# A change to a kernel

A Trainium2 kernel in raw Bass. Each change is traced through the code before it is run; then its result is given, and at the end why.

## The inputs

From the reference program:

~~~python
D_MODEL = 1024
BATCH = 1
SEQ = 512
DEPTH = 2
DEC_BATCH = 8
DEC_SEQ = 1
PAST_LEN = 256
PAGE_SIZE = 128
GROUP_W = D_MODEL // 4
HEAD_DIM = 64
N_HEADS_A = GROUP_W // HEAD_DIM
N_KV_HEADS = N_HEADS_A
N_IDX_HEADS = 8
IDX_DIM = 32
TOPK_MAX = 256
Q_BLOCK = 128
ROPE_THETA = 500000.0
B_W = GROUP_W
B_CONV = 3
C_W = GROUP_W
C_CONV = 31
D_HEAD_DIM = 64
D_HEADS = GROUP_W // D_HEAD_DIM
D_W = D_HEADS * D_HEAD_DIM
D_GROUPS = 2
D_STATE = 128
D_CONV = 4
D_XBC = D_W + 2 * D_GROUPS * D_STATE
SSD_CHUNK = 128
A_W = N_HEADS_A * HEAD_DIM
KV_W = N_KV_HEADS * HEAD_DIM
MIX_W = A_W + B_W + C_W + D_W
IN_SIZES = (A_W, KV_W, KV_W, N_IDX_HEADS * IDX_DIM, IDX_DIM, N_IDX_HEADS, B_W, B_W, B_W, 2 * C_W, D_W, D_XBC, D_HEADS)
IN_W = sum(IN_SIZES)
D_FF = -(-8 * D_MODEL // (3 * 256)) * 256
RMS_EPS = 1e-6
LN_EPS = 1e-5
kernel_name = 'hybrid_dsa_conv_ssd_decoder_step'
~~~

The reference program's inputs, by name, type and shape:

~~~text
x_prompt: float32 [1, 512, 1024]
x_sample: float32 [8, 1, 1024]
cache_k: float32 [2, 20, 128, 4, 64]
cache_v: float32 [2, 20, 128, 4, 64]
cache_kidx: float32 [2, 20, 128, 32]
page_table: int32 [8, 2]
state_bconv: float32 [2, 8, 2, 256]
state_cconv: float32 [2, 8, 30, 256]
state_dconv: float32 [2, 8, 3, 768]
state_ssm: float32 [2, 8, 4, 64, 128]
w_in: float32 [2, 1024, 3372]
w_out: float32 [2, 1024, 1024]
g_pre_mix: float32 [2, 1024]
g_post_mix: float32 [2, 1024]
g_pre_ffn: float32 [2, 1024]
g_post_ffn: float32 [2, 1024]
bconv_w: float32 [2, 3, 256]
cconv_w: float32 [2, 31, 256]
cconv_b: float32 [2, 256]
cln_g: float32 [2, 256]
cln_b: float32 [2, 256]
dconv_w: float32 [2, 4, 768]
dconv_b: float32 [2, 768]
dt_bias: float32 [2, 4]
a_log: float32 [2, 4]
d_skip: float32 [2, 4]
d_norm: float32 [2, 256]
ffn_gate: float32 [2, 1024, 2816]
ffn_up: float32 [2, 1024, 2816]
ffn_down: float32 [2, 2816, 1024]
~~~

## The kernel

This version passes the check below. Parts that the changes do not touch are left out, as marked.

~~~python
from contextlib import ExitStack
import numpy as np
import concourse.bass as bass
from concourse import mybir
F32 = mybir.dt.float32
F32R = mybir.dt.float32r
I32 = mybir.dt.int32
ALU = mybir.AluOpType
ACT = mybir.ActivationFunctionType
AX = mybir.AxisListType
P = 128
D_MODEL, SEQ, DEPTH, NS, PAST, PAGE = 1024, 512, 2, 8, 256, 128
HEADS, HD, IH, ID = 4, 64, 8, 32
TOPK_PROMPT, TOPK_SAMPLE = 128, 64
THETA = 500000.0
B_CONV, C_CONV, D_CONV = 3, 31, 4
D_FF = 2816
N_STATE = 128
W = 256
T = SEQ + NS
HALF = T // 2
KC = D_MODEL // P
FFC = D_FF // P
# ... lines 24 to 32 left out
ROWS_A = [("g_pre_mix", 8), ("g_post_mix", 8), ("g_pre_ffn", 8), ("g_post_ffn", 8), ("bconv_w", 6),
          ("cconv_w", 62), ("cconv_b", 2), ("cln_g", 2), ("cln_b", 2), ("d_norm", 2)]
ROWS_B = [("dconv_w", 24), ("dconv_b", 6)]
AT = {}
for _rows, _base in ((ROWS_A, 0), (ROWS_B, sum(n for _, n in ROWS_A))):
    for _name, _n in _rows:
        AT[_name] = _base
        _base += _n
NA_ROWS, NB_ROWS = sum(n for _, n in ROWS_A), sum(n for _, n in ROWS_B)
CONST = {}
# ... lines 43 to 75 left out
    a, _ = CONST["eps"]
    c[:, a], c[:, a + 1] = RMS_EPS, LN_EPS
    return c
def hybrid_decoder(nc, d, out):
# ... lines 80 to 90 left out
    def sem(name):
        sems.append(ctx.enter_context(nc.semaphore(name)))
        return sems[-1]
    with ctx:
# ... lines 95 to 99 left out
        all_par = sb("all_par", [P, DEPTH, NA_ROWS + NB_ROWS])
        par = sb("par", [P, 1, NA_ROWS + NB_ROWS])
        small = sb("small", [P, 64])
        pages = sb("pages", [1, 2 * NS], I32)
# ... lines 104 to 106 left out
        ctx_b = sb("ctx_b", [P, 2, NS, B_CONV])
        ctx_c = sb("ctx_c", [P, 2, NS, C_CONV])
        ctx_d = sb("ctx_d", [P, 6, NS, D_CONV])
# ... lines 110 to 116 left out
        u_hi, u_lo = over("u_hi", "u", 0, [P, KC, T]), over("u_lo", "side", 0, [P, KC, T])
        hid_hi, hid_lo = over("hid_hi", "hid", 0, [P, FFC, T]), over("hid_lo", "arena", 0, [P, FFC, T])
        y_lo = [over(f"y_lo{k}", *(("hid", (12 + k) * T) if k < 6 else ("ya", (k - 6) * T)), [P, 1, T]) for k in range(KC)]
# ... lines 120 to 125 left out
        PS = ctx.enter_context(nc.psum_tensor("PS", [P, 8, 512], F32))
        def view(t, at, *dims):
            n = int(np.prod(dims))
            v = t[:, at:at + n]
            names = "abcd"[:len(dims)]
            if len(dims) == 1:
                return v
            return v.rearrange(f"p ({' '.join(names)}) -> p {' '.join(names)}",
                               **{k: m for k, m in zip(names[:-1], dims[:-1])})
# ... lines 135 to 137 left out
        def pcol(name, i):
            return par[:, 0, AT[name] + i:AT[name] + i + 1]
        ident, ones = const("ident"), const("ones")
        feat = view(hid, 0, 18, T)
        BX, GB, GC, GA, GG, ZG, XBC = 0, 2, 4, 6, 8, 10, 12
# ... lines 143 to 155 left out
        squares = view(arena, 3744, KC, T)
        rows_of = [[view(arena, 4096 + (2 * l + q) * P, P) for q in range(2)] for l in range(DEPTH)]
        rows_cc, rows_cb, rows_cd = view(arena, 8160, 2, W), view(arena, 8672, W), view(arena, 8928, 3 * W)
        h_t = view(arena, 2048, HEADS, HD)
        read_c = view(arena, 0, HEADS, SEQ)
        decay = view(arena, 3744, 4 * QT, P)
        ecs = view(arena, 5792, HEADS, SEQ)
        xb_tok = view(arena, 7840, QT, 2 * W)
        xw = view(arena, 9888, QT, W)
        scaled = view(arena, 0, KC, T)
# ... lines 166 to 171 stand in the diff
        dt_rows = view(side, 3120, 2, HEADS, HD)[0:NS]
        temp = view(side, 4096, 4, T)
        ki_cache = view(side, 6176, 2 * NS, ID)
        prod_i = view(side, 6688, 512)
# ... lines 176 to 191 left out
        pool_tmp = [arena[:, 10928:11440], sb("pool_tmp", [P, SEQ])[:, :]]
# ... lines 193 to 205 left out
        def pair(i):
            return PS[:, 2 * i:2 * i + 2, 0:HALF]
        def bank(i):
            return PS[:, i, :]
        def halves(ap):
            return ap.rearrange("p (h n) -> p h n", h=2)
        def row(t, l):
            return t[bass.ds(l, 1)]
        const_in, rows_in, sample_in = sem("const_in"), sem("rows_in"), sem("sample_in")
        params_in, params_turned = sem("params_in"), sem("params_turned")
# ... lines 216 to 228 stand in the diff
                        at = 0
                        for name, n in rows:
                            src = d[name][l:l + 1]
                            src = src.rearrange("o (c p) -> (o c) p", p=P) if src.ndim == 2 else \
                                src.rearrange("o t (c p) -> (o t c) p", p=P)
                            sp.dma_start(tile[at:at + n, :], src).then_inc(params_in, 16)
                            at += n
                sp.wait_ge(sample_in, 32)
# ... lines 237 to 268 stand in the diff
        tails_stored, ssm_in = sem("tails_stored"), sem("ssm_in")
# ... lines 270 to 277 left out
        m_scaled_ready, m_hi_ready, m_lo_ready = sem("m_scaled_ready"), sem("m_hi_ready"), sem("m_lo_ready")
# ... lines 279 to 285 stand in the diff
        feat_summed, feat_ready = sem("feat_summed"), sem("feat_ready")
        dec_pe, dec_dve, dec_max, dec_exp, dec_out = (sem("dec_pe"), sem("dec_dve"), sem("dec_max"), sem("dec_exp"),
# ... lines 288 to 293 left out
        vec, pool_step, conv_c_done, conv_c_started = sem("vec"), sem("pool_step"), sem("conv_c_done"), sem("conv_c_started")
        conv_d_done, conv_d_act, segments, dec_rows = (sem("conv_d_done"), sem("conv_d_act"), sem("segments"),
# ... lines 296 to 300 left out
        decd_pe, decd_dve, decd_act = sem("decd_pe"), sem("decd_dve"), sem("decd_act")
        glu_act, gate_in, tails_turned, tails_ready = (sem("glu_act"), sem("gate_in"), sem("tails_turned"),
                                                       sem("tails_ready"))
        ssm_done = sem("ssm_done")
        cln_pe, cln_act, cln_dve = sem("cln_pe"), sem("cln_act"), sem("cln_dve")
        dn_pe, dn_act, dn_dve = sem("dn_pe"), sem("dn_act"), sem("dn_dve")
        b_done = sem("b_done")
        out_summed, out_ready = sem("out_summed"), sem("out_ready")
        raw_in = [sem(f"raw_in{i}") for i in range(4)]
        part_hi, part_lo = sem("part_hi"), sem("part_lo")
        u_scaled, u_hi_ready, u_lo_ready = sem("u_scaled"), sem("u_hi_ready"), sem("u_lo_ready")
        gate_summed, up_summed, gate_ready = sem("gate_summed"), sem("up_summed"), sem("gate_ready")
        hidden_made, hidden_hi, hidden_lo = sem("hidden_made"), sem("hidden_hi"), sem("hidden_lo")
        y_hi_ready, y_lo_ready = sem("y_hi_ready"), sem("y_lo_ready")
        down_part, down_ready = sem("down_part"), sem("down_ready")
# ... lines 316 to 318 left out
        GU0 = KC
        DN0 = GU0 + 2 * FFC
        DOWN_PARTS = [(0, 6), (6, 6), (12, 5), (17, 5)]
        feat_tiles = []
        for s in FEAT_SLABS:
            for c in range(2):
                feat_tiles.append((s, c))
# ... lines 326 to 331 stand in the diff
            with nc.Block() as block:
                @block.sync
                def _(sp):
                    l = layer
                    def slab(n, w):
                        if n >= 2:
                            sp.wait_ge(slab_lo, n - 1)
                        sp.dma_start(slab_raw[n % 2][:, :, 0:w], cols("w_in", n * W, w)).then_inc(slab_in[n % 2], 16)
# ... lines 340 to 378 left out
                    def gate_up(j, col):
                        src = row(d["ffn_up" if j % 2 else "ffn_gate"], l)\
                            .rearrange("o (k p) n -> p (o k) n", p=P)[:, :, bass.ds(col, P)]
                        sp.dma_start(raw[j], src).then_inc(raw_in[j], 16)
                    with sp.Fori(0, FFC // 2) as i:
                        for j in range(4):
                            sp.wait_ge(part_lo, i * 4 + (GU0 + j - 3))
                            gate_up(j, i * (2 * P) + (j // 2) * P)
                    def down(q, col):
                        k, n = DOWN_PARTS[q]
                        src = row(d["ffn_down"], l).rearrange("o (k p) n -> p (o k) n", p=P)[:, k:k + n, bass.ds(col, P)]
                        sp.dma_start(raw[q][:, 0:n, :], src).then_inc(raw_in[q], 16)
                    with sp.Fori(0, KC) as m:
                        for q in range(4):
                            sp.wait_ge(part_lo, m * 4 + (DN0 + q - 3))
# ... lines 394 to 417 stand in the diff
                        if s == 2:
                            pe.wait_ge(root_ready, 1)
                            pe.wait_ge(states_in, 64)
                            per = 4 * (C_CONV - 1)
# ... lines 422 to 437 left out
                        for t in range(QT + 1):
                            m = P if t < QT else NS
                            to = bank(2 + g % 6)[0:m, 0:w]
# ... lines 441 to 592 left out
                    for c in range(QT):
                        to = bank(6 + c % 2)
# ... lines 595 to 600 left out
                    for c in range(QT):
# ... lines 602 to 614 left out
                        for h in range(HEADS):
                            r = HD * (h % 2)
                            to = bank(2 + h // 2)[r:r + HD, c * P:(c + 1) * P]
                            last = pe.matmul(to, xb_tok[:, c, h * HD:(h + 1) * HD], decay[:, h * QT + c, :],
                                             start=True, stop=(c == 0))
# ... lines 620 to 626 stand in the diff
                                for h in range(2):
                                    last = pe.matmul(pair(0)[:, h, :], ones, feat[:, GG + k, h * HALF:(h + 1) * HALF],
                                                     start=(k == 0), stop=(k == 1))
                            last.then_inc(cln_pe, 1)
                    pe.wait_ge(cln_act, 2)
                    for k in range(2):
                        for h in range(2):
                            last = pe.matmul(pair(0)[:, h, :], ones, temp[:, k, h * HALF:(h + 1) * HALF],
# ... lines 635 to 641 left out
                    for q in range(4):
                        last = pe.transpose(bank(4)[0:NS, q * P:(q + 1) * P], dc[:, 2 + q, SEQ:T], ident)
                    last.then_inc(decd_pe, 1)
                    pe.wait_ge(decd_dve, 1)
                    for b in range(NS):
                        if b >= 2:
# ... lines 648 to 697 stand in the diff
                        if s == 4:
# ... lines 699 to 701 left out
                        act.copy(tw_hi[s % 2][:, :, 0:w], slab_raw[s % 2][:, :, 0:w]).then_inc(slab_hi, 1)
                    slab_upper(0)
                    root_of(0, pair(0), 1.0 / D_MODEL, 0)
                    for k in range(KC):
                        act.wait_ge(m_scaled_ready, k + 1)
                        act.copy(u_hi[:, k, :], m_scaled[:, k, :]).then_inc(m_hi_ready, 1)
# ... lines 708 to 710 left out
                    for s in range(N_TOK):
                        w = W if s < 4 else ID + IH
                        for t in range(QT + 1):
                            act.wait_ge(tok_summed, g + 1)
                            if t < QT:
                                to = (tok_q, tok_k, tok_v, tok_qi, kiw)[s][:, t, :]
                            else:
                                to = tok8[:, s * W:s * W + w]
# ... lines 719 to 830 left out
                    for c in range(2):
                        act.activation(feat[:, GG + c, :], feat[:, GG + c, :], ACT.Silu, bias=pcol("cln_b", c))\
                           .then_inc(cln_act, 1)
                    act.wait_ge(tails_stored, layer * (16 * N_TAILS) + 16 * N_TAILS)
                    act.wait_ge(cln_act, 5)
                    y_upper(4, feat[:, GG:GG + 2, :])
                    act.wait_ge(dn_dve, 1)
                    for c in range(2):
                        act.activation(temp[:, 2 + c, :], feat[:, ZG + c, :], ACT.Square).then_inc(dn_act, 1)
                    act.wait_ge(dn_pe, 1)
                    act.activation(halves(root[:, :]), pair(1), ACT.Sqrt, bias=const("eps")[:, 0:1], scale=1.0 / W)\
                       .then_inc(dn_act, 1)
                    act.wait_ge(dn_dve, 3)
                    y_upper(6, feat[:, ZG:ZG + 2, :])
# ... lines 845 to 852 stand in the diff
                        act.activation(squares[:, k, :], x[:, k, :], ACT.Square).then_inc(squares_ready, 1)
                    root_of(2, pair(1), 1.0 / D_MODEL, 0)
                    for k in range(KC):
                        act.wait_ge(u_scaled, k + 1)
                        act.copy(u_hi[:, k, :], scaled[:, k, :]).then_inc(u_hi_ready, 1)
                    act.wait_ge(stored, layer * (16 * N_SSM) + 16 * N_SSM)
                    def hidden_tile(i, c, next_n):
                        for q, summed in ((0, gate_summed), (1, up_summed)):
                            part = GU0 + 2 * c + q + 2
                            upper(part, summed, i * 2 + (c + 1), i * 16 + 16 * (part // 4 + 1), next_n)
                            if q == 0:
                                act.activation(halves(hid_gate[:, c, :]), pair(2 * c), ACT.Silu).then_inc(gate_ready, 1)
                        act.wait_ge(hidden_made, i * 2 + (c + 1))
                        act.copy(hid_hi[:, bass.ds(i * 2 + c, 1), :], hid_f[:, c:c + 1, :]).then_inc(hidden_hi, 1)
# ... lines 867 to 872 left out
                    def down_tile(i, c, parts):
                        for q in parts:
                            part = DN0 + 4 * c + q + 2
# ... lines 876 to 878 left out
                        act.copy(u[:, bass.ds(i * 2 + c, 1), :].rearrange("p o (h n) -> p (o h) n", h=2), pair(c))\
                           .then_inc(down_ready, 1)
                        act.activation(ffn_squares[:, bass.ds(i * 2 + c, 1), :].rearrange("p o (h n) -> p (o h) n", h=2),
                                       pair(c), ACT.Square).then_inc(down_ready, 1)
                    with act.Fori(0, KC // 2 - 1) as i:
                        down_tile(i, 0, range(4))
                        down_tile(i, 1, range(4))
# ... lines 886 to 891 stand in the diff
                    def step(ins):
                        ins.then_inc(vec, 1)
                        made[0] += 1
                    def settle():
                        dve.wait_ge(vec, made[0])
                    def normalise(n, gain, to, made_sem, hi_sem, lo_sem, lower):
# ... lines 898 to 1073 left out
                    dve.tensor_scalar(self_p[0:32, :], const("sample_of_row")[0:32, :], p_row[0:32, 256:257], None, ALU.mult)\
                       .then_inc(dec_dve, 1)
# ... lines 1076 to 1081 stand in the diff
                        s = score[:, blk - 1, 0:keys]
                        dve.wait_ge(idx_rect, n + 1)
                        if h == 0:
                            dve.tensor_scalar(s, rect[:, n % 2, 0:keys], w, None, ALU.mult).then_inc(idx_added, 1)
                        else:
                            dve.wait_ge(idx_added, n)
                            dve.scalar_tensor_tensor(s, rect[:, n % 2, 0:keys], w, s, ALU.mult, ALU.add).then_inc(idx_added, 1)
                    dve.wait_ge(idx_added, len(IDX))
# ... lines 1090 to 1108 stand in the diff
                            dve.tensor_tensor(feat[:, GA + c, :], feat[:, GA + c, :], feat[:, GG + c, :], ALU.mult).then_inc(gate_in, 1)
                        dve.wait_ge(gate_in, 2)
                        for c in range(2):
                            step(dve.tensor_copy(ctx_c[:, c, :, C_CONV - 1], feat[:, GA + c, SEQ:T]))
                        settle()
# ... lines 1114 to 1120 stand in the diff
                            step(dve.max(chunk_best[:, blk - 1, :], score[:, blk - 1, 0:(blk + 1) * P]))
                        settle()
# ... lines 1123 to 1125 left out
                    settle()
                    for blk in range(1, QT):
# ... lines 1128 to 1153 stand in the diff
                    dve.wait_ge(gate_in, 4)
# ... lines 1155 to 1166 stand in the diff
                        w = pcol("cconv_w", 2 * (C_CONV - 1 - back))
                        acc = feat[:, GG, back:SEQ]
                        if back:
                            settle()
                            step(dve.scalar_tensor_tensor(acc, feat[:, GA, 0:SEQ - back], w, acc, ALU.mult, ALU.add))
                        else:
                            step(dve.tensor_scalar(acc, feat[:, GA, 0:SEQ], w, pcol("cconv_b", 0), ALU.mult, ALU.add))
# ... lines 1174 to 1199 left out
                    dve.sem_inc(conv_c_done, 1)
                    def lower(part, count, n=KC):
                        dve.wait_ge(part_hi, count)
                        dve.tensor_tensor(w_lo[part % 2][:, 0:n, :], raw[part % 4][:, 0:n, :],
                                          w_hi[part % 2][:, 0:n, :].bitcast(F32), ALU.subtract).then_inc(part_lo, 1)
                    def y_lower(k, source):
                        dve.wait_ge(y_hi_ready, k // 2 + 1)
                        for c in range(2):
                            dve.tensor_tensor(y_lo[k + c][:, 0, :], source[:, c, :], u_hi[:, k + c, :].bitcast(F32), ALU.subtract)\
# ... lines 1209 to 1214 stand in the diff
                    dve.wait_ge(dt_pe, 6)
# ... lines 1216 to 1224 left out
                    dve.sem_inc(dt_dve, 1)
# ... lines 1226 to 1236 left out
                    for c in range(QT):
                        dve.wait_ge(ssd_act, HEADS + 1 + c)
                        dve.tensor_tensor(xw[:, c, :].rearrange("p (h c) -> p h c", c=HD),
                                          xb_tok[:, c, 0:W].rearrange("p (h c) -> p h c", c=HD),
                                          we4[:, c, :].unsqueeze(2).broadcast_to([P, HEADS, HD]), ALU.mult).then_inc(ssd_dve, 1)
# ... lines 1242 to 1250 left out
                    settle()
# ... lines 1252 to 1258 stand in the diff
                                step(dve.scalar_tensor_tensor(f, pair(0), -1.0 / W, f, ALU.mult, ALU.add))
                            settle()
                            dve.sem_inc(cln_dve, 1)
# ... lines 1262 to 1265 left out
                        else:
                            end = ecs[:, :, (c + 1) * P - 1].unsqueeze(2).broadcast_to([P, HEADS, HD])
                            step(dve.tensor_tensor(h_t, h_t, end, ALU.mult))
                            settle()
                            dve.tensor_tensor(flat_h, flat_h, new, ALU.add).then_inc(state_dve, 1)
# ... lines 1271 to 1360 left out
                def _(pool):
# ... lines 1362 to 1381 left out
                    for t, name in ((bconv_sample, "state_bconv"), (cconv_sample, "state_cconv"), (dconv_sample, "state_dconv")):
# ... lines 1383 to 1409 stand in the diff
                                              (tail_d, 3, dconv_prompt, dconv_sample)):
# ... lines 1411 to 1414 left out
                    pool.dma_start(row(ssm_prompt, l)[0:1, 0].rearrange("o (c h) p n -> (h p) (o c) n", c=2), ssm_rows)\
# ... lines 1416 to 1421 stand in the diff
                    pool.wait_ge(stored, layer * (16 * N_SSM) + 16 * N_SSM)
# ... lines 1423 to 1427 left out
        with nc.Block() as block:
            @block.tensor
            def _(pe):
                for t in range(QT + 1):
                    m = P if t < QT else NS
                    for q in range(2):
                        n = 2 * t + q
                        if n >= 8:
                            pe.wait_ge(y_copied, n - 7)
                        for c in range(4):
                            last = pe.transpose(bank(n % 8)[0:m, c * P:(c + 1) * P], x[:, 4 * q + c, t * P:t * P + m], ident)
                        last.then_inc(y_turned, 1)
            @block.vector
            def _(dve):
                for t in range(QT + 1):
                    m = P if t < QT else NS
                    for q in range(2):
                        dve.wait_ge(y_turned, 2 * t + q + 1)
                        dve.tensor_copy(y_rows[0:m, t, 512 * q:512 * (q + 1)], bank((2 * t + q) % 8)[0:m, :]).then_inc(y_copied, 1)
            @block.sync
            def _(sp):
                for t in range(QT + 1):
                    sp.wait_ge(y_copied, 2 * t + 2)
                    to = y_prompt[0, t * P:(t + 1) * P, :] if t < QT else y_sample.rearrange("b s f -> (b s) f")
                    sp.dma_start(to, y_rows[0:P if t < QT else NS, t, :]).then_inc(y_stored, 16)
                sp.wait_ge(y_stored, 16 * (QT + 1))
# ... lines 1454 to 1478 left out
~~~

## The check

Each version is built for the chip and then run in the instruction-level simulator with its race detector on. The run must end, and the outputs must be finite and agree with the reference within bounds. A version can fail by a data race, a semaphore race, a deadlock, NaN or inf, wrong values, a read of memory that it has not written, or a refusal by the build. The simulator fills memory that was never written with NaN and refuses most reads of bytes that still belong to an earlier tile. The race detector takes semaphore waits and drains, with what follows from them, as order. Queue order serves between TensorE's matmuls and transposes, except in the row-tile case below; on another engine it does not order a compute instruction's write after an earlier compute instruction's read, whatever the distance. It also counts as data races, when nothing orders them, two engines on one PSUM bank and 32-partition quadrant, reads included; two matmuls from different row tiles of one tiling mode into one bank and quadrant; and two Pool instructions in which different Q7 cores both read or both write the same 16 partitions, the cores being counted from each operand's start partition. A wait on an engine's compute instruction covers its earlier compute instructions. Most reads of SBUF or PSUM bytes last written under another tensor's name are refused, padding included.

## Change 1, to the kernel above

~~~diff
--- before.py
+++ after.py
@@ -166,6 +166,7 @@
         m_scaled = view(arena, 3744, KC, T)
         hid_gate, hid_f = ya, view(side, KC * T, 2, T)
         ffn_squares = view(side, 0, KC, T)
+        OUT_PAIR = [0, 2, 3, 1]
         mix = view(hid, 0, KC, T)
         k_cache = view(side, 0, 2 * NS, W)
         dc = view(side, 0, 6, T)
@@ -216,13 +217,15 @@
         x_turned, x_copied, x8_turned = sem("x_turned"), sem("x_copied"), sem("x8_turned")
         x_rows = view(arena, 0, QT, D_MODEL)
         x8 = side[0:NS, 0:D_MODEL]
+        x_squares = u
+        x_squared, x_summed = sem("x_squared"), sem("x_summed")
         with nc.Block() as block:
             @block.sync
             def _(sp):
+                sp.dma_start(x8, d["x_sample"].rearrange("b s f -> (b s) f")).then_inc(sample_in, 16)
                 sp.dma_start(cst[:, :], d["constants"]).then_inc(const_in, 16)
                 for t in range(QT):
                     sp.dma_start(x_rows[:, t, :], d["x_prompt"][0, t * P:(t + 1) * P, :]).then_inc(rows_in, 16)
-                sp.dma_start(x8, d["x_sample"].rearrange("b s f -> (b s) f")).then_inc(sample_in, 16)
                 sp.dma_start(pages[:, :], d["page_table"].rearrange("(o b) g -> o (b g)", o=1)).then_inc(sample_in, 16)
                 for l in range(DEPTH):
                     for rows, tile in zip((ROWS_A, ROWS_B), rows_of[l]):
@@ -237,32 +240,45 @@
             @block.tensor
             def _(pe):
                 pe.wait_ge(const_in, 16)
+                pe.wait_ge(sample_in, 16)
+                for c in range(KC):
+                    last = pe.transpose(bank(7)[:, c * NS:(c + 1) * NS], x8[:, c * P:(c + 1) * P], ident[0:NS, 0:NS])
+                last.then_inc(x8_turned, 1)
                 pe.wait_ge(rows_in, 16 * QT)
                 for c in range(KC):
+                    if c == 7:
+                        pe.wait_ge(x_copied, 1)
                     for t in range(QT):
                         last = pe.transpose(bank(c)[:, t * P:(t + 1) * P], x_rows[:, t, c * P:(c + 1) * P], ident)
                     last.then_inc(x_turned, 1)
-                pe.wait_ge(sample_in, 32)
-                pe.wait_ge(x_copied, 1)
-                for c in range(KC):
-                    last = pe.transpose(bank(0)[:, c * NS:(c + 1) * NS], x8[:, c * P:(c + 1) * P], ident[0:NS, 0:NS])
-                last.then_inc(x8_turned, 1)
                 pe.wait_ge(params_in, 16 * DEPTH * (len(ROWS_A) + len(ROWS_B)))
-                pe.wait_ge(x_copied, DEPTH + 1)
+                pe.wait_ge(x_copied, DEPTH + 3)
                 for l in range(DEPTH):
-                    pe.transpose(bank(1 + l)[:, 0:NA_ROWS], rows_of[l][0][0:NA_ROWS, :], ident[0:NA_ROWS, 0:NA_ROWS])
-                    pe.transpose(bank(1 + l)[:, NA_ROWS:NA_ROWS + NB_ROWS], rows_of[l][1][0:NB_ROWS, :],
+                    pe.transpose(bank(2 + l)[:, 0:NA_ROWS], rows_of[l][0][0:NA_ROWS, :], ident[0:NA_ROWS, 0:NA_ROWS])
+                    pe.transpose(bank(2 + l)[:, NA_ROWS:NA_ROWS + NB_ROWS], rows_of[l][1][0:NB_ROWS, :],
                                  ident[0:NB_ROWS, 0:NB_ROWS]).then_inc(params_turned, 1)
+                for k in range(KC):
+                    pe.wait_ge(x_squared, k + 1)
+                    for h in range(2):
+                        last = pe.matmul(pair(0)[:, h, :], ones, x_squares[:, k, h * HALF:(h + 1) * HALF],
+                                         start=(k == 0), stop=(k == KC - 1))
+                last.then_inc(x_summed, 1)
+                pe.wait_ge(x_summed, 1)
+            @block.scalar
+            def _(act):
+                for k in range(KC):
+                    act.wait_ge(x_copied, k + 2)
+                    act.activation(x_squares[:, k, :], x[:, k, :], ACT.Square).then_inc(x_squared, 1)
             @block.vector
             def _(dve):
+                dve.wait_ge(x8_turned, 1)
+                dve.tensor_copy(x[:, :, SEQ:T], view(PS[:, 7, :], 0, KC, NS)).then_inc(x_copied, 1)
                 for c in range(KC):
                     dve.wait_ge(x_turned, c + 1)
                     dve.tensor_copy(x[:, c, 0:SEQ], bank(c)).then_inc(x_copied, 1)
-                dve.wait_ge(x8_turned, 1)
-                dve.tensor_copy(x[:, :, SEQ:T], view(PS[:, 0, :], 0, KC, NS)).then_inc(x_copied, 1)
                 for l in range(DEPTH):
                     dve.wait_ge(params_turned, l + 1)
-                    dve.tensor_copy(all_par[:, l, :], bank(1 + l)[:, 0:NA_ROWS + NB_ROWS]).then_inc(x_copied, 1)
+                    dve.tensor_copy(all_par[:, l, :], bank(2 + l)[:, 0:NA_ROWS + NB_ROWS]).then_inc(x_copied, 1)
                 dve.wait_ge(x_copied, KC + 1 + DEPTH)
         nc.all_engine_barrier()
         kv_stored, stored, state_copied = sem("kv_stored"), sem("stored"), sem("state_copied")
@@ -279,7 +295,7 @@
         params_ready = sem("params_ready")
         states_turned, states_ready = sem("states_turned"), sem("states_ready")
         squares_ready, sums_ready, root_ready = sem("squares_ready"), sem("sums_ready"), sem("root_ready")
-        x_updated = sem("x_updated")
+        x_updated, added = sem("x_updated"), sem("added")
         tok_summed, tok_ready = sem("tok_summed"), sem("tok_ready")
         rope_done, turn_done, turned_ready = sem("rope_done"), sem("turn_done"), sem("turned_ready")
         rows_spread, rows_used = sem("rows_spread"), sem("rows_used")
@@ -326,6 +342,7 @@
         FEAT_AT = {sc: i for i, sc in enumerate(feat_tiles)}
         def feat_count(*chunks):
             return 1 + max(FEAT_AT[(c // 2, c % 2)] for c in chunks)
+        CONV_C_EARLY = 5
         STEPS = [(blk, h) for blk in range(QT) for h in range(HEADS)]
         IDX = [(blk, h) for blk in range(1, QT) for h in range(IH)]
         with nc.Fori(0, DEPTH) as layer:
@@ -394,24 +411,30 @@
                             down(q, m * P)
                 @block.tensor
                 def _(pe):
-                    def sum_squares(to, ready, first, each, squares=squares):
+                    def sum_squares(to, ready, first):
                         for k in range(KC):
-                            pe.wait_ge(ready, first + each * (k + 1))
+                            pe.wait_ge(ready, first + k + 1)
                             for h in range(2):
                                 last = pe.matmul(to[:, h, :], ones, squares[:, k, h * HALF:(h + 1) * HALF],
                                                  start=(k == 0), stop=(k == KC - 1))
                         last.then_inc(sums_ready, 1)
+                    def sum_added(to, squares, n, ready, value):
+                        for k, (s, v) in ((0, (added, n)), (KC - 1, (ready, value))):
+                            pe.wait_ge(s, v)
+                            for h in range(2):
+                                last = pe.matmul(to[:, h, :], ones, squares[:, k, h * HALF:(h + 1) * HALF],
+                                                 start=(k == 0), stop=(k > 0))
+                        last.then_inc(sums_ready, 1)
                     chunks = lambda t, n=KC: [t[:, k, :] for k in range(n)]
-                    def split_product(to, part, a_hi, a_lo, ks, first, last):
+                    def split_product(to, part, a_hi, a_lo, ks, first, last, base=0):
                         whi, wlo = w_hi[part % 2], w_lo[part % 2]
-                        for n, k in enumerate(ks):
-                            begin, end = first and n == 0, last and n == len(ks) - 1
+                        for k in ks:
+                            begin, end = first and k == ks[0], last and k == ks[-1]
                             for w, a in ((whi, a_hi), (whi, a_lo), (wlo, a_hi)):
                                 for h in range(2):
-                                    ins = pe.matmul(to[:, h, :], w[:, n, :], a[k][:, h * HALF:(h + 1) * HALF],
+                                    ins = pe.matmul(to[:, h, :], w[:, k - base, :], a[k][:, h * HALF:(h + 1) * HALF],
                                                     start=(begin and w is whi and a is a_hi), stop=(end and w is wlo))
                         return ins
-                    sum_squares(pair(0), squares_ready, 0, 1)
                     g = 0
                     for s in range(N_TOK):
                         w = W if s < 4 else ID + IH
@@ -620,7 +643,7 @@
                             if c >= 1:
                                 last = pe.matmul(to, h_t[:, h, :], read_c[:, h, c * P:(c + 1) * P], start=False, stop=True)
                         last.then_inc(state_pe, 1)
-                        if c == 1:
+                        if c == 2:
                             pe.wait_ge(cln_dve, 1)
                             pe.wait_ge(conv_c_done, 2)
                             for k in range(2):
@@ -648,50 +671,71 @@
                             pe.wait_ge(decd_dve, b)
                         pe.matmul(bank(4 + b % 2), ident[0:NS, b:b + 1].broadcast_to([NS, P]), bc_rows,
                                   start=True, stop=True).then_inc(decd_pe, 1)
+                    y_lows = [t[:, 0, :] for t in y_lo]
+                    pe.wait_ge(cln_act, 3)
+                    pe.wait_ge(decd_dve, NS + 1)
+                    pe.wait_ge(y_lo_ready, 4)
+                    pe.wait_ge(part_lo, 1)
+                    split_product(pair(OUT_PAIR[0]), 0, chunks(u_hi), y_lows, range(4), True, False)
                     pe.wait_ge(dn_act, 2)
                     for c in range(2):
                         for h in range(2):
                             last = pe.matmul(pair(1)[:, h, :], ones, temp[:, 2 + c, h * HALF:(h + 1) * HALF],
                                              start=(c == 0), stop=(c == 1))
                     last.then_inc(dn_pe, 1)
-                    pe.wait_ge(cln_act, 3)
+                    pe.wait_ge(y_lo_ready, 6)
+                    split_product(pair(OUT_PAIR[0]), 0, chunks(u_hi), y_lows, range(4, 6), False, False)
+                    pe.wait_ge(part_lo, 2)
+                    split_product(pair(OUT_PAIR[1]), 1, chunks(u_hi), y_lows, range(6), True, False)
+                    pe.wait_ge(y_lo_ready, KC)
+                    for m in range(2):
+                        split_product(pair(OUT_PAIR[m]), m, chunks(u_hi), y_lows, range(6, KC), False, True)\
+                            .then_inc(out_summed, 1)
                     pe.wait_ge(dn_act, 3)
-                    pe.wait_ge(y_lo_ready, KC)
-                    for m in range(KC):
+                    for m in range(2, KC):
                         if m >= 4:
                             pe.wait_ge(out_ready, 2 * (m - 3))
                         pe.wait_ge(part_lo, m + 1)
-                        split_product(pair(m % 4), m, chunks(u_hi), [t[:, 0, :] for t in y_lo], range(KC), True, True)\
+                        split_product(pair(OUT_PAIR[m % 4]), m, chunks(u_hi), y_lows, range(KC), True, True)\
                             .then_inc(out_summed, 1)
                     pe.wait_ge(out_ready, 2 * 5)
-                    sum_squares(pair(0), out_ready, 0, 2)
-                    pe.wait_ge(out_ready, 2 * 6)
-                    sum_squares(pair(1), squares_ready, KC, 1)
+                    sum_added(pair(0), squares, KC - 2, out_ready, 2 * KC)
+                    pe.wait_ge(out_ready, 2 * KC)
+                    sum_squares(pair(1), squares_ready, 0)
                     pe.wait_ge(out_ready, 2 * KC)
                     pe.wait_ge(root_ready, 3)
-                    pe.wait_ge(u_lo_ready, KC)
-                    with pe.Fori(0, FFC // 2) as i:
+                    def hidden_product(i, c, q, summed):
+                        pe.wait_ge(part_lo, i * 4 + (GU0 + 2 * c + q + 1))
+                        split_product(pair(2 * c + q), q, chunks(u_hi), chunks(u_lo), range(KC), True, True).then_inc(summed, 1)
+                    pe.wait_ge(part_lo, GU0 + 1)
+                    for k in range(KC):
+                        pe.wait_ge(u_lo_ready, k + 1)
+                        last = split_product(pair(0), 0, chunks(u_hi), chunks(u_lo), [k], k == 0, k == KC - 1)
+                    last.then_inc(gate_summed, 1)
+                    hidden_product(0, 0, 1, up_summed)
+                    hidden_product(0, 1, 0, gate_summed)
+                    hidden_product(0, 1, 1, up_summed)
+                    with pe.Fori(1, FFC // 2) as i:
                         for c in range(2):
                             for q, summed in ((0, gate_summed), (1, up_summed)):
-                                pe.wait_ge(part_lo, i * 4 + (GU0 + 2 * c + q + 1))
-                                split_product(pair(2 * c + q), q, chunks(u_hi), chunks(u_lo), range(KC), True, True).then_inc(summed, 1)
+                                hidden_product(i, c, q, summed)
                     pe.wait_ge(hidden_lo, FFC)
                     with pe.Fori(0, KC // 2) as i:
                         for c in range(2):
                             pe.wait_ge(down_ready, i * 4 + (2 * c + 2))
                             for q, (k, n) in enumerate(DOWN_PARTS):
                                 pe.wait_ge(part_lo, i * 8 + (DN0 + 4 * c + q + 1))
-                                split_product(pair(c), q, chunks(hid_hi, FFC), chunks(hid_lo, FFC), range(k, k + n), q == 0, q == 3)\
+                                split_product(pair(c), q, chunks(hid_hi, FFC), chunks(hid_lo, FFC), range(k, k + n), q == 0, q == 3, k)\
                                     .then_inc(down_part, 1)
-                    sum_squares(pair(2), down_ready, 4, 2, ffn_squares)
+                    sum_added(pair(2), ffn_squares, 2 * (KC - 2), down_ready, 2 * KC + 4)
+                    sum_squares(pair(0), squares_ready, KC)
                 @block.scalar
                 def _(act):
                     def root_of(n, sums, scale, eps):
-                        act.wait_ge(sums_ready, n + 1)
+                        if n:
+                            act.wait_ge(sums_ready, n)
                         act.activation(halves(root[:, :]), sums, ACT.Sqrt, bias=const("eps")[:, eps:eps + 1], scale=scale)\
                            .then_inc(root_ready, 1)
-                    for k in range(KC):
-                        act.activation(squares[:, k, :], x[:, k, :], ACT.Square).then_inc(squares_ready, 1)
                     def slab_upper(s):
                         w = W if s < 4 else ID + IH + HEADS
                         act.wait_ge(slab_in[s % 2], 16 * (s // 2 + 1))
@@ -845,8 +889,8 @@
                     for m in range(KC):
                         act.wait_ge(out_summed, m + 1)
                         upper(m + 2, out_summed, m + 1, 16 * ((m + 2) // 4 + 1))
-                        act.copy(halves(mix[:, m, :]), pair(m % 4)).then_inc(out_ready, 1)
-                        act.activation(halves(squares[:, m, :]), pair(m % 4), ACT.Square).then_inc(out_ready, 1)
+                        act.copy(halves(mix[:, m, :]), pair(OUT_PAIR[m % 4])).then_inc(out_ready, 1)
+                        act.activation(halves(squares[:, m, :]), pair(OUT_PAIR[m % 4]), ACT.Square).then_inc(out_ready, 1)
                     root_of(1, pair(0), 1.0 / D_MODEL, 0)
                     for k in range(KC):
                         act.wait_ge(x_updated, k + 1)
@@ -886,6 +930,9 @@
                     down_tile(KC // 2 - 1, 0, range(4))
                     down_tile(KC // 2 - 1, 1, range(2))
                     root_of(3, pair(2), 1.0 / D_MODEL, 0)
+                    for k in range(KC):
+                        act.wait_ge(x_updated, KC + k + 1)
+                        act.activation(squares[:, k, :], x[:, k, :], ACT.Square).then_inc(squares_ready, 1)
                 @block.vector
                 def _(dve):
                     made = [0]
@@ -1076,6 +1123,38 @@
                     dve.wait_ge(dec_pe, 3)
                     step(dve.tensor_copy(p_col.rearrange("p g m -> p (g m)"), bank(7)[:, 0:64]))
                     dve.tensor_copy(self_pt[0:NS, :], bank(7)[0:NS, 64:96]).then_inc(dec_dve, 1)
+                    def conv(to, source, name, chunk, taps, bias, chunks):
+                        w = lambda tap: pcol(name, tap * chunks + chunk)
+                        if bias is None:
+                            step(dve.tensor_scalar(to[:, 0:SEQ], source[:, 0:SEQ], w(taps - 1), None, ALU.mult))
+                        else:
+                            step(dve.tensor_scalar(to[:, 0:SEQ], source[:, 0:SEQ], w(taps - 1), bias, ALU.mult, ALU.add))
+                        for back in range(1, taps):
+                            settle()
+                            step(dve.scalar_tensor_tensor(to[:, back:SEQ], source[:, 0:SEQ - back], w(taps - 1 - back),
+                                                          to[:, back:SEQ], ALU.mult, ALU.add))
+                    def conv8(to, window, name, taps, chunks, scratch, bias):
+                        w = par[:, 0, AT[name]:AT[name] + taps * chunks].rearrange("p (t c) -> p c t", c=chunks)
+                        pr = scratch[:, 0:chunks * NS * taps].rearrange("p (c b t) -> p c b t", b=NS, t=taps)
+                        for c in range(chunks):
+                            step(dve.tensor_tensor(pr[:, c], window[:, c], w[:, c].unsqueeze(1).broadcast_to([P, NS, taps]), ALU.mult))
+                        settle()
+                        for c in range(chunks):
+                            step(dve.tensor_reduce(to[:, c, SEQ:T], pr[:, c], AX.X, ALU.add))
+                        settle()
+                        if bias is not None:
+                            for c in range(chunks):
+                                step(dve.tensor_scalar(to[:, c, SEQ:T], to[:, c, SEQ:T], pcol(bias, c), None, ALU.add))
+                            settle()
+                    dve.wait_ge(feat_ready, feat_count(*range(XBC, XBC + 6)))
+                    for c in range(6):
+                        step(dve.tensor_copy(ctx_d[:, c, :, D_CONV - 1], feat[:, XBC + c, SEQ:T]))
+                    settle()
+                    conv8(dc, ctx_d, "dconv_w", D_CONV, 6, prod_i, "dconv_b")
+                    for c in range(6):
+                        conv(dc[:, c, :], feat[:, XBC + c, :], "dconv_w", c, D_CONV, pcol("dconv_b", c), 6)
+                    settle()
+                    dve.sem_inc(conv_d_done, 1)
                     for n, (blk, h) in enumerate(IDX):
                         keys = (blk + 1) * P
                         w = kiw[:, blk, ID + h:ID + h + 1]
@@ -1090,19 +1169,6 @@
                     for blk in range(1, QT):
                         own = score[:, blk - 1, blk * P:(blk + 1) * P]
                         step(dve.tensor_tensor(own, own, const("future"), ALU.add))
-                    def conv8(to, window, name, taps, chunks, scratch, bias):
-                        w = par[:, 0, AT[name]:AT[name] + taps * chunks].rearrange("p (t c) -> p c t", c=chunks)
-                        pr = scratch[:, 0:chunks * NS * taps].rearrange("p (c b t) -> p c b t", b=NS, t=taps)
-                        for c in range(chunks):
-                            step(dve.tensor_tensor(pr[:, c], window[:, c], w[:, c].unsqueeze(1).broadcast_to([P, NS, taps]), ALU.mult))
-                        settle()
-                        for c in range(chunks):
-                            step(dve.tensor_reduce(to[:, c, SEQ:T], pr[:, c], AX.X, ALU.add))
-                        settle()
-                        if bias is not None:
-                            for c in range(chunks):
-                                step(dve.tensor_scalar(to[:, c, SEQ:T], to[:, c, SEQ:T], pcol(bias, c), None, ALU.add))
-                            settle()
                     def gate_c():
                         dve.wait_ge(feat_ready, feat_count(GA, GA + 1, GG, GG + 1))
                         for c in range(2):
@@ -1114,7 +1180,7 @@
                         conv8(feat[:, GG:GG + 2, :], ctx_c, "cconv_w", C_CONV, 2, prod_i, "cconv_b")
                         dve.sem_inc(cln_dve, 1)
                     for r in range(TOPK_PROMPT // 8):
-                        if r == 6:
+                        if r == 4:
                             gate_c()
                         settle()
                         for blk in range(1, QT):
@@ -1128,26 +1194,6 @@
                         s = score[:, blk - 1, 0:(blk + 1) * P]
                         step(dve.tensor_scalar(s, s, TAKEN, MASKED, ALU.not_equal, ALU.mult))
                     settle()
-                    def conv(to, source, name, chunk, taps, bias, chunks):
-                        w = lambda tap: pcol(name, tap * chunks + chunk)
-                        if bias is None:
-                            step(dve.tensor_scalar(to[:, 0:SEQ], source[:, 0:SEQ], w(taps - 1), None, ALU.mult))
-                        else:
-                            step(dve.tensor_scalar(to[:, 0:SEQ], source[:, 0:SEQ], w(taps - 1), bias, ALU.mult, ALU.add))
-                        for back in range(1, taps):
-                            settle()
-                            step(dve.scalar_tensor_tensor(to[:, back:SEQ], source[:, 0:SEQ - back], w(taps - 1 - back),
-                                                          to[:, back:SEQ], ALU.mult, ALU.add))
-                    dve.wait_ge(feat_ready, feat_count(*range(XBC, XBC + 6)))
-                    for c in range(6):
-                        step(dve.tensor_copy(ctx_d[:, c, :, D_CONV - 1], feat[:, XBC + c, SEQ:T]))
-                    settle()
-                    conv8(dc, ctx_d, "dconv_w", D_CONV, 6, prod_i, "dconv_b")
-                    for c in range(6):
-                        conv(dc[:, c, :], feat[:, XBC + c, :], "dconv_w", c, D_CONV, pcol("dconv_b", c), 6)
-                    settle()
-                    dve.sem_inc(conv_d_done, 1)
-                    dve.wait_ge(dec_pe, 4)
                     dve.wait_ge(feat_ready, feat_count(GC, GC + 1, BX, BX + 1, GB, GB + 1))
                     for c in range(2):
                         dve.tensor_tensor(feat[:, GC + c, :], feat[:, GC + c, :], feat[:, BX + c, :], ALU.mult).then_inc(gate_in, 1)
@@ -1155,12 +1201,6 @@
                     for c in range(2):
                         step(dve.tensor_copy(ctx_b[:, c, :, B_CONV - 1], feat[:, GC + c, SEQ:T]))
                     settle()
-                    conv8(feat[:, BX:BX + 2, :], ctx_b, "bconv_w", B_CONV, 2, prod_i, None)
-                    for c in range(2):
-                        conv(feat[:, BX + c, :], feat[:, GC + c, :], "bconv_w", c, B_CONV, None, 2)
-                    settle()
-                    for c in range(2):
-                        dve.tensor_tensor(feat[:, BX + c, :], feat[:, BX + c, :], feat[:, GB + c, :], ALU.mult).then_inc(b_done, 1)
                     taps_left = list(range(C_CONV))
                     def conv_c_tap():
                         back = taps_left.pop(0)
@@ -1209,6 +1249,12 @@
                                .then_inc(y_lo_ready, 1)
                     lower(0, 1)
                     lower(1, 2)
+                    conv8(feat[:, BX:BX + 2, :], ctx_b, "bconv_w", B_CONV, 2, prod_i, None)
+                    for c in range(2):
+                        conv(feat[:, BX + c, :], feat[:, GC + c, :], "bconv_w", c, B_CONV, None, 2)
+                    settle()
+                    for c in range(2):
+                        dve.tensor_tensor(feat[:, BX + c, :], feat[:, BX + c, :], feat[:, GB + c, :], ALU.mult).then_inc(b_done, 1)
                     dve.wait_ge(dt_pe, 1)
                     cs4, dt4, we4 = (t.rearrange("p (c h) -> p c h", h=HEADS) for t in (cst_tok, dt_tok, w_end))
                     step(dve.tensor_copy(cst_tok, bank(6)[:, 0:QT * HEADS]))
@@ -1252,7 +1298,7 @@
                     dve.sem_inc(ssd_dve, 1)
                     flat_h = h_t.rearrange("p h c -> p (h c)")
                     for c in range(QT):
-                        if c == 2:
+                        if c == 3:
                             dve.wait_ge(cln_pe, 1)
                             for k in range(2):
                                 f = halves(feat[:, GG + k, :])
@@ -1383,27 +1429,30 @@
                         n = t.shape[2]
                         pool.dma_start(row(t, l)[:, :, 0:n - 1].rearrange("o b t c -> (o b) t c"),
                                        row(d[name], l)[:, :, 1:n].rearrange("o b t c -> (o b) t c")).then_inc(state_copied, 16)
+                    def conv_c_tap(back):
+                        w = pcol("cconv_w", 2 * (C_CONV - 1 - back) + 1)
+                        acc = feat[:, GG + 1, back:SEQ]
+                        if back == 0:
+                            pool.tensor_scalar(acc, feat[:, GA + 1, 0:SEQ], w, pcol("cconv_b", 1), ALU.mult, ALU.add)\
+                                .then_inc(pool_step, 1)
+                            return
+                        tap = pool_tmp[back % 2][:, back:SEQ]
+                        pool.tensor_scalar(tap, feat[:, GA + 1, 0:SEQ - back], w, None, ALU.mult).then_inc(pool_step, 1)
+                        pool.wait_ge(pool_step, 2 * back)
+                        pool.tensor_tensor(acc, acc, tap, ALU.add).then_inc(pool_step, 1)
                     for f in range(2, len(feat_tiles)):
                         tile_lower(f)
+                        if f == len(feat_tiles) - CONV_C_EARLY:
+                            pool.wait_ge(gate_in, 2)
+                            pool.wait_ge(cln_dve, 1)
+                        if f >= len(feat_tiles) - CONV_C_EARLY:
+                            conv_c_tap(f - len(feat_tiles) + CONV_C_EARLY)
                     pool.wait_ge(feat_summed, len(feat_tiles))
                     pool.dma_start(ssm, row(d["state_ssm"], l).rearrange("o b (c h) p n -> (h p) (o b c) n", c=2))\
                         .then_inc(ssm_in, 16)
-                    pool.wait_ge(gate_in, 2)
-                    pool.wait_ge(cln_dve, 1)
-                    made, c = 1, 1
-                    w = lambda tap: pcol("cconv_w", 2 * tap + c)
-                    pool.tensor_scalar(feat[:, GG + c, 0:SEQ], feat[:, GA + c, 0:SEQ], w(C_CONV - 1), pcol("cconv_b", c),
-                                       ALU.mult, ALU.add).then_inc(pool_step, 1)
-                    for back in range(1, C_CONV):
-                        tap = pool_tmp[back % 2][:, back:SEQ]
-                        pool.tensor_scalar(tap, feat[:, GA + c, 0:SEQ - back], w(C_CONV - 1 - back),
-                                           None, ALU.mult).then_inc(pool_step, 1)
-                        made += 1
-                        pool.wait_ge(pool_step, made)
-                        acc = feat[:, GG + c, back:SEQ]
-                        pool.tensor_tensor(acc, acc, tap, ALU.add).then_inc(pool_step, 1)
-                        made += 1
-                    pool.wait_ge(pool_step, made)
+                    for back in range(CONV_C_EARLY, C_CONV):
+                        conv_c_tap(back)
+                    pool.wait_ge(pool_step, 2 * C_CONV - 1)
                     pool.sem_inc(conv_c_done, 1)
                     pool.wait_ge(tails_ready, 4)
                     for src, lo, t_p, t_s in ((tail_b, 2, bconv_prompt, bconv_sample), (tail_c, 30, cconv_prompt, cconv_sample),
@@ -1416,6 +1465,14 @@
                         .then_inc(stored, 16)
                     pool.wait_ge(ssm_done, 1)
                     pool.dma_start(row(ssm_sample, l).rearrange("o b (c h) p n -> (h p) (o b c) n", c=2), ssm).then_inc(stored, 16)
+                    def add_squares(squares, n, ready, first):
+                        for m in range(1, KC - 1):
+                            pool.wait_ge(ready, first + 2 * (m + 1))
+                            if n + m > 1:
+                                pool.wait_ge(added, n + m - 1)
+                            pool.tensor_tensor(squares[:, 0, :], squares[:, 0, :], squares[:, m, :], ALU.add).then_inc(added, 1)
+                    add_squares(squares, 0, out_ready, 0)
+                    add_squares(ffn_squares, KC - 2, down_ready, 4)
                     pool.wait_ge(kv_stored, layer * (16 * N_KV) + 16 * N_KV)
                     pool.wait_ge(state_copied, layer * (16 * N_STATES) + 16 * N_STATES)
                     pool.wait_ge(tails_stored, layer * (16 * N_TAILS) + 16 * N_TAILS)
~~~

### Trace

1. Hunks in order.
- `OUT_PAIR = [0, 2, 3, 1]` permutes the PSUM pairs of the output projection.
- Prologue: `x_squares = u`; semaphores `x_squared`, `x_summed`; the `x8` DMA moves first; the `x8` transposes go to bank 7 under a `sample_in` wait of 16; parameter transposes go to banks 2 and 3; the squares of `x` are summed into `pair(0)`.
- Semaphore `added`; constant `CONV_C_EARLY = 5`.
- PE: `sum_added`, a `base` in `split_product`, no sum at the layer's start, projection split by `y_lo_ready`, first hidden tile peeled, a sum for the next layer at the end.
- ACT: `root_of(0)` without a wait; squares of `x` at the layer's end.
- DVE: the `dconv` convolution moves before the index loop, `gate_c` to r = 4, the `bconv` convolution after `lower(1, 2)`, the layer-norm step to c = 3; `dve.wait_ge(dec_pe, 4)` is dropped.
- Pool: conv C taps interleaved with `tile_lower`; `add_squares` for both norms.

2. Prologue banks. PE fills bank 7, columns 0 to 63, and increments `x8_turned`. DVE copies to `x[:, :, SEQ:T]`, making `x_copied` 1. PE then does c = 0 to 6 in banks 0 to 6, and at c = 7 runs `pe.wait_ge(x_copied, 1)`, so bank 7 is free. DVE copies c = 0 at count 2, c = 3 at count 5, c = 7 at count 9. `pe.wait_ge(x_copied, DEPTH + 3)` is 5, which covers banks 0 to 3. The parameter transposes into banks 2 and 3 are therefore safe, and so are the square sums in banks 0 and 1.

3. Prologue squares. Does ACT read a whole chunk? `act.wait_ge(x_copied, k + 2)` is 2 at k = 0, 5 at k = 3 and 9 at k = 7. Chunk k lands at exactly that count, and the eight sample columns landed at count 1. PE waits `x_squared` 1 to 8 and reads columns 0:260 and 260:520. The bytes of `u` are written by ACT first under that name. The final `pe.wait_ge(x_summed, 1)` precedes the all-engine barrier. This closes.

4. Prologue input of `x8`. The writer is `sp.dma_start(x8, ...).then_inc(sample_in, 16)`. The next user of this semaphore is `sp.dma_start(pages[:, :], ...).then_inc(sample_in, 16)`, issued a few DMAs later on the same queue. Between the two, SP executes no wait. The reader's wait is now `pe.wait_ge(sample_in, 16)`; the removed one was `pe.wait_ge(sample_in, 32)`. Can 16 be reached without all of `x8`? The total of the two increments is 32, so 16 can come from `x8` alone, from `pages` alone, or from a mixture of partial engine completions.

5. Does queue position settle step 4? The Trainium skill's DMA page says completion is not FIFO per issuing engine and that two DMAs in flight on one semaphore can fill each other's count; it asks for one semaphore per in-flight transfer. `x8` has 8 partitions while `pages` is a single-row transfer, so they may use different sets of engines. The intervening `cst` and `x_rows` DMAs use other semaphores and SP waits on none. `pe.wait_ge(const_in, 16)` shows the constants landed, which does not order the `pages` increment. SP's own `sp.wait_ge(sample_in, 32)` comes after both were issued and orders nothing for PE. Thus nothing separates the `pages` increment from PE's wait at 16: a wait that different increments can meet.

6. Norm sums in a layer. ACT makes `out_ready` 2 per m. Pool at m = 1 waits 4, at m = 3 waits 8 and `added` 2, at m = 6 waits 14 and `added` 5. So chunks 0 to 6 are summed at `added` 6. PE waits 6, then 16 for chunk 7. The FFN sum starts with `added` 6 and ends at 12; `down_ready` values run from 8 to 18, and PE waits 20, which is 4 plus 16. All operands are SBUF, legal for Pool. The chain is fully ordered.

7. Root numbering. The layer's first sum now comes from the prologue or the previous layer's end. In the layer `sums_ready` is 1, 2, 3 for roots 1, 2, 3, and the last sum makes 4. `root_of` waits n, which matches. The last sum waits `squares_ready` 9 to 16, after ACT waits `x_updated` 9 to 16. The second residual update's increments are in lines left out, so whether 16 is reached cannot be read.

8. Projection. m = 0 uses `pair(0)` after `cln_act` 3, the square root that consumed it. m = 1 uses `pair(2)`, banks 4 and 5, after `decd_dve` NS + 1 = 9. m = 3 uses `pair(1)` and follows `dn_act` 3, the reader of the norm sum there. m = 4 waits `out_ready` 2, m = 7 waits 8, which frees the same entry of `OUT_PAIR`. `split_product` with base 0 indexes weights k = 0 to 7; for the down parts base is 0, 6, 12, 17, giving local indices from 0. Start is set only for k = 0 of each group, while m = 0 and m = 1 are open in different banks. This closes.

9. Peeled hidden tile. Part 0 waits `GU0 + 1`, then each k waits `u_lo_ready` k + 1, ending at 8. The loop from 1 continues `part_lo` at 4 further per trip. Counts of `gate_summed` and `up_summed` are 2 each before the loop, the same total as one trip.

10. Conv C on Pool. Tap 0 makes `pool_step` 1; tap 1 makes 2, and its sum waits 2 and makes 3; tap 30 ends at 61, equal to `2 * C_CONV - 1`. The five early taps sit with the last five feature tiles. Their gates `gate_in` 2 and `cln_dve` 1 come from `gate_c`, which waits features GA and GG. The feature order is in lines left out, so absence of a cycle there is not proved.

11. Moved DVE convolutions. `dc` covers `side` 0 to 3119, the space of `k_cache`. The move goes behind a `dec_pe` 3 wait, and readers after that are in lines left out. The dropped `dec_pe` 4 wait guarded work of which only a part, the `bconv` convolution, is now further down; its covered access is not visible.

12. Weighing. Steps 7, 10 and 11 leave only unseen lines in doubt. Step 4 lies in the first instructions of the kernel and exists on every schedule: two unordered DMAs increment `sample_in` by 16 each and PE waits for 16. So the forecast is a semaphore race, reported in the prologue.

Verdict before the run: it fails with a semaphore race (chance of passing: 9 in 100).

### Result

The version failed with a semaphore race.

~~~text
SemaphoreRace: PE (I-116) waits for semaphore $102 sample_in >= 16, which can be met by SP (I-80) (incremented it to 16) and also by SP (I-86) (incremented it to 32): on hardware the wait may pass after either.
~~~

## Trying a fix

Steps 4 and 5 found it: PE's wait for `sample_in >= 16` (I-116) can be met by the `x8` DMA, I-80, or the `pages` DMA, I-86. Waiting on SP before `pages` is issued orders its increment after the one counted and keeps the total 32.

~~~diff
--- before.py
+++ after.py
@@ -227,4 +227,5 @@
                 for t in range(QT):
                     sp.dma_start(x_rows[:, t, :], d["x_prompt"][0, t * P:(t + 1) * P, :]).then_inc(rows_in, 16)
+                sp.wait_ge(sample_in, 16)
                 sp.dma_start(pages[:, :], d["page_table"].rearrange("(o b) g -> o (b g)", o=1)).then_inc(sample_in, 16)
                 for l in range(DEPTH):
~~~

Only `x8` can bring `sample_in` to 16 before SP passes the new wait, so the increment of `pages` follows everything that PE counts. The wait needs nothing from another engine, and `sp.wait_ge(sample_in, 32)` still ends at 32, so no deadlock or count arises. The remaining risk is a fault this one hid: the moved convolutions, the dropped `dec_pe` wait or the early Pool taps, whose partners are partly in left-out lines. Chance of passing: 82 in 100.

The patched version passed the check.

The run confirms that the inserted `sp.wait_ge(sample_in, 16)` removes the race and leaves no second fault that the check finds; the patched version was not run on a chip. It cures the fault but adds more order than needed: `pages` and the parameter loads behind it are not issued until `x8` has landed, which gives up that overlap. A semaphore for `pages` alone would keep it, with `sp.wait_ge(sample_in, 32)` replaced by waits for 16 on each of the two semaphores.

## Why change 1 failed

The rule is that, while two DMAs in flight raise one semaphore, a count below the sum of their increments does not show that either has landed. It comes from the message and from the Trainium skill's DMA page, by which the 16 may even be a mixture of both. Before the change PE waited for 32, the sum of both, so only full completion could satisfy it.

The trace in hindsight. The forecast before the first run was right, and for the real cause; steps 4 and 5 decided it.

Step 11 is loose: "`dc` covers `side` 0 to 3119, the space of `k_cache`". `dc` is 6 × 520 = 3120 columns, but `k_cache` is 16 × 256 = 4096, columns 0 to 4095, so `dc` covers only part of it.

Steps 7, 10 and 11 ended on left-out lines. The patched version keeps those hunks unchanged and passed, so the check finds no fault in the doubts over `x_updated`, the feature order or the dropped `dec_pe` wait.

To carry over. When a change lowers a wait so that a consumer starts after the first of several DMAs, list every DMA that increments that semaphore. If another can be in flight at the wait, position on the issuing queue does not identify which one completed. The wait is safe if it counts all of them, or if each increment that it does not count is ordered after the wait or after the increments that it counts.
